# A change to a kernel

A Trainium2 kernel in Tile. Each change is traced through the code before it is run; then its result is given, and at the end why.

## The inputs

From the reference program:

~~~python
D_MODEL = 1024
BATCH = 1
SEQ = 1024
DEPTH = 1
NSA_HEADS = 8
NSA_KV_HEADS = 2
NSA_HEAD_DIM = 64
NSA_GROUP = NSA_HEADS // NSA_KV_HEADS
NSA_WIDTH = NSA_HEADS * NSA_HEAD_DIM
NSA_KV_WIDTH = NSA_KV_HEADS * NSA_HEAD_DIM
CMP_BLOCK = 32
CMP_STRIDE = 16
CMP_HIDDEN = 256
SEL_BLOCK = 64
N_SELECT = 8
WINDOW = 512
QUERY_BLOCK = 64
GDN_HEADS = 4
GDN_HEAD_DIM = 128
GDN_WIDTH = GDN_HEADS * GDN_HEAD_DIM
GDN_CONV = 4
GDN_CHUNK = 64
MIX_WIDTH = NSA_WIDTH + GDN_WIDTH
D_FF = 2816
FFN_CONV = 3
EPS = 1e-6
SPLIT_SIZES = (NSA_WIDTH, 6 * NSA_KV_WIDTH, 3 * NSA_HEADS, 3 * GDN_WIDTH, GDN_WIDTH, GDN_HEADS, GDN_HEADS)
IN_WIDTH = sum(SPLIT_SIZES)
SPLIT_POINTS = tuple(int(v) for v in np.cumsum(SPLIT_SIZES)[:-1])
kernel_name = "hymba_nsa_gdn_convffn"
_drawn_inputs = setup_inputs
def setup_inputs(seed: int = 0) -> dict:
    key = jax.random.key(seed)
    ks = jax.random.split(key, 24)
    L = DEPTH
    f32 = jnp.float32
    nrm = lambda k, shape, scale: jax.random.normal(k, shape, f32) * scale
    dt = jnp.exp(jax.random.uniform(ks[13], (L, GDN_HEADS), f32, np.log(1e-3), np.log(1e-1)))
    return {
        "x": nrm(ks[0], (BATCH, SEQ, D_MODEL), 1.0),
        "norm_mix": 1.0 + nrm(ks[1], (L, D_MODEL), 0.02),
        "w_in": nrm(ks[2], (L, D_MODEL, IN_WIDTH), D_MODEL ** -0.5),
        "cmp_pos_k": nrm(ks[3], (L, CMP_BLOCK, NSA_HEAD_DIM), 0.1),
        "cmp_pos_v": nrm(ks[4], (L, CMP_BLOCK, NSA_HEAD_DIM), 0.1),
        "cmp_k_w1": nrm(ks[5], (L, CMP_BLOCK * NSA_HEAD_DIM, CMP_HIDDEN), (CMP_BLOCK * NSA_HEAD_DIM) ** -0.5),
        "cmp_k_b1": nrm(ks[6], (L, CMP_HIDDEN), 0.01),
        "cmp_k_w2": nrm(ks[7], (L, CMP_HIDDEN, NSA_HEAD_DIM), CMP_HIDDEN ** -0.5),
        "cmp_v_w1": nrm(ks[8], (L, CMP_BLOCK * NSA_HEAD_DIM, CMP_HIDDEN), (CMP_BLOCK * NSA_HEAD_DIM) ** -0.5),
        "cmp_v_b1": nrm(ks[9], (L, CMP_HIDDEN), 0.01),
        "cmp_v_w2": nrm(ks[10], (L, CMP_HIDDEN, NSA_HEAD_DIM), CMP_HIDDEN ** -0.5),
        "nsa_norm": 1.0 + nrm(ks[11], (L, NSA_WIDTH), 0.02),
        "gdn_conv": nrm(ks[12], (L, GDN_CONV, 3 * GDN_WIDTH), GDN_CONV ** -0.5),
        "gdn_a_log": jnp.log(jax.random.uniform(ks[14], (L, GDN_HEADS), f32, 1.0, 16.0)),
        "gdn_dt_bias": dt + jnp.log(-jnp.expm1(-dt)),
        "gdn_norm": 1.0 + nrm(ks[15], (L, GDN_HEAD_DIM), 0.02),
        "w_out": nrm(ks[16], (L, MIX_WIDTH, D_MODEL), MIX_WIDTH ** -0.5),
        "norm_ffn": 1.0 + nrm(ks[17], (L, D_MODEL), 0.02),
        "ffn_up": nrm(ks[18], (L, D_MODEL, 2 * D_FF), D_MODEL ** -0.5),
        "ffn_conv": nrm(ks[19], (L, FFN_CONV, 2 * D_FF), FFN_CONV ** -0.5),
        "ffn_down": nrm(ks[20], (L, D_FF, D_MODEL), D_FF ** -0.5),
        "norm_final": 1.0 + nrm(ks[21], (D_MODEL,), 0.02),
    }
def setup_inputs(seed=0):
    import zlib
    import numpy as np
    out = dict(_drawn_inputs(seed))
    spreads = {}
    factors = {'cmp_pos_k': 2.844,
     'cmp_k_b1': 8.0,
     'cmp_v_b1': 5.808,
     'nsa_norm': 4.494,
     'gdn_norm': 8.0,
     'norm_ffn': 4.633,
     'norm_final': 2.748}
    for name, (base, spread) in spreads.items():
        noise = np.random.default_rng([zlib.crc32(name.encode()), seed]).standard_normal(out[name].shape)
        drawn = base * np.exp(spread * noise) if base else spread * noise
        out[name] = jnp.asarray(drawn.astype(out[name].dtype))
    for name, factor in factors.items():
        out[name] = (out[name] * factor).astype(out[name].dtype)
    return out
~~~

## The kernel

This version passes the check below. Parts that the changes do not touch are left out, as marked.

~~~python
from contextlib import ExitStack
import numpy as np
import concourse.bass as bass
import concourse.tile as tile
from concourse import mybir
from concourse._compat import with_exitstack
F32 = mybir.dt.float32
F32R = mybir.dt.float32r
BF16 = mybir.dt.bfloat16
AF = mybir.ActivationFunctionType
ALU = mybir.AluOpType
AX = mybir.AxisListType
PSUM = bass.MemoryType.PSUM
DRAM = bass.MemoryType.DRAM
P = 128
# ... lines 16 to 21 left out
EPS = 1e-6
NEG = -1.0e30
# ... lines 24 to 72 left out
def interleave(gens, part=None):
    live = [[0, n, g] for g, n in gens]
    while live:
        e = min(live, key=lambda e: (e[0] + 0.5) / e[1])
        e[0] += 1
        if next(e[2], live) is live or (e[2] is part and e[0] >= e[1]):
# ... lines 79 to 84 left out
def split_weight(K, src, n=1024, low=None, pool=None, tags=("wh", "wl"), bufs=None, wr=None):
# ... lines 86 to 90 left out
    nc.scalar.activation(wh, raw, AF.Copy)
# ... lines 92 to 100 left out
def rsqrt_col(K, out, in_, n, scale, bias):
    nc = K.nc
    nc.vector.tensor_scalar(out=out, in0=in_, scalar1=scale, scalar2=bias, op0=ALU.mult, op1=ALU.add)
    nc.gpsimd.tensor_tensor(out=out, in0=out, in1=K.mhalf[:, 0:n], op=ALU.pow)
def norm_transpose(K, tiles, get_tile, put, pool, psum, tag, banks, xtile=None):
    nc = K.nc
    xs = {}
    ps = {}
# ... lines 109 to 132 left out
def norm_one(K, xt, pool, psum, put):
    xn = pool.tile([P, DM], F32, name="nt_xn", tag="nt_xn", bufs=5)
    norm_tile(K, xt, xn, pool)
    for k0 in range(0, NK, 4):
        ps = psum.tile([P, 4, P], F32, name="nt_ps", tag="px")
        for k in range(4):
            K.nc.tensor.transpose(ps[:, k, :], xn[:, (k0 + k) * P:(k0 + k + 1) * P], K.ident)
        for k in range(4):
            put(k0 + k, ps[:, k, :])
def put_parts(K, h, l, ps, g):
    K.nc.scalar.activation(h, ps, AF.Copy, scale=g)
    K.nc.vector.scalar_tensor_tensor(out=l, in0=ps, scalar=g, in1=h.bitcast(F32), op0=ALU.mult, op1=ALU.subtract)
def proj_block(K, w, b):
    wh, wl = w
    ps = K.pp.tile([P, 512], F32, name="proj_ps", tag="proj")
# ... lines 148 to 151 left out
def gdn_gates(K, b, tp, psum):
# ... lines 153 to 156 left out
    nc.scalar.activation(sg, K.G[:, tt, 0:28], AF.Exp, scale=-1.0)
# ... lines 158 to 164 left out
    nc.scalar.activation(y, ax, AF.Exp, scale=-1.0)
# ... lines 166 to 184 left out
    ps = psum.tile([P, 4, 16], F32, name="g_ps", tag="ga", bufs=1)
# ... lines 186 to 196 left out
    ps = K.pg.tile([P, 4, P], F32, name="tr_ps", tag="ga", bufs=1)
# ... lines 198 to 201 left out
    return K.gt.tile([P, P], F32, name="junk", tag="junk")
def gdn_pre(K, p):
# ... lines 204 to 210 left out
    for t in (2 * p, 2 * p + 1):
# ... lines 212 to 223 left out
        for h in range(4):
            nc.vector.tensor_tensor_reduce(out=B[:, h], in0=kk[:, h, 0, :], in1=K.dmask, op0=ALU.mult, op1=ALU.add,
                                           scale=1.0, scalar=EPS, accum_out=sm[:, 0, h:h + 1])
# ... lines 227 to 280 left out
def gdn_solve(K, t, st):
# ... lines 282 to 291 left out
    for c in range(2):
# ... lines 293 to 296 left out
        nc.scalar.activation(qs[64 * c + 32:64 * c + 64], qps[r], AF.Copy)
# ... lines 298 to 311 left out
    nc.scalar.activation(vv, ups, AF.Copy)
    nc.vector.tensor_copy(wq[:, :, 0:64], wps[:, :, 0:64])
    nc.scalar.activation(wq[:, :, 192:256], wps[:, :, 64:128], AF.Copy)
    st.u = vv
def gdn_scan(K, t, st):
# ... lines 317 to 323 left out
    for c in range(2):
# ... lines 325 to 330 left out
        nc.scalar.activation(o[r], m[ro], AF.Copy)
# ... lines 332 to 337 left out
        K.S = S
# ... lines 339 to 342 left out
def gdn_out(K, t, st):
# ... lines 344 to 352 left out
    ps = K.pg.tile([P, 4, P], F32, name="ot_ps", tag="gb", bufs=2)
# ... lines 354 to 360 left out
    nc.scalar.activation(mg[:, :, 0:P], mx, AF.Copy)
    nc.gpsimd.tensor_tensor(out=mg[:, :, P:2 * P], in0=mx, in1=mg[:, :, 0:P].bitcast(F32), op=ALU.subtract)
    nc.sync.dma_start(K.d_mix[t], st.wq)
def seven(K, o, D, T, bank, rows, order, sums):
# ... lines 365 to 368 left out
    def product(ps, a, b, first=True):
# ... lines 370 to 372 left out
    def copy(out, ps):
        nc.scalar.activation(out, ps, AF.Copy)
# ... lines 375 to 391 left out
    copy(fa[:, t1], x)
def pair_sums(K, ra, rb, ss, split):
    nc = K.nc
    def comb(out, x, y, op):
        nc.vector.tensor_tensor(out=out, in0=x, in1=y, op=op)
    a11, a12, a21, a22 = ra[:, 0:512], ra[:, 512:], rb[:, 0:512], rb[:, 512:]
    o1 = split(ra, 0)
    s2, s3 = ss[:, 0:512], ss[:, 512:]
    comb(s3, a11, a21, ALU.subtract)
    comb(a21, a21, a22, ALU.add)
    comb(s2, a21, a11, ALU.subtract)
    o2 = split(ss, 1)
    o3 = split(rb, 2)
    comb(a12, a12, s2, ALU.subtract)
    return (*o1, *o2, *o3, *split(a12, 3))
def both_parts(K, pool, tags, src, eng, n=1024):
    nc = K.nc
    h = pool.tile([P, n], F32R, name="op_h", tag=tags[0], bufs=tags[2])
    nc.scalar.activation(h, src, AF.Copy)
    l = pool.tile([P, n], F32R, name="op_l", tag=tags[1], bufs=tags[2])
    K.last_split = eng.tensor_tensor(out=l, in0=src, in1=h.bitcast(F32), op=ALU.subtract)
    return [(h[:, c:c + 512], l[:, c:c + 512]) for c in range(0, n, 512)]
def conv_tiles(K, T, wp):
    nc, A = K.nc, K.A
    D = [[(K.hH[:, k, t], K.hL[:, k, t]) for k in ks] for ks, t in
         ((range(4), slice(0, 512)), (range(4, 8), slice(0, 512)), (range(4, 8), slice(512, 1024)))]
    with ExitStack() as st:
        rp = st.enter_context(K.tc.tile_pool(name="rows", bufs=1))
        pp = st.enter_context(K.tc.tile_pool(name="pcv", bufs=2, space=PSUM))
        bank = lambda n: pp.tile([P, 512], F32, name="cv_ps", tag=n)
        def load(pool, ct, bufs):
            w = pool.tile([P, DM], F32, name="w_raw", tag="raw", bufs=bufs)
            nc.sync.dma_start(w, A["w_gdn"][ct])
            return w
        def split(src, j):
            if j % 2:
                return both_parts(K, wp, ("oh", "ol", 2), src, nc.vector, 1024 if j == 1 else 512)
            return both_parts(K, K.wp, ("wh", "wl", 2), src, nc.vector if j else nc.gpsimd)
        def prepare(ct):
            ra, rb = load(K.wr, ct, 2), load(wp, ct + 1, 1)
            return pair_sums(K, ra, rb, wp.tile([P, DM], F32, name="ss", tag="ss"), split)
        def convolve(ct, row):
            tap = lambda j: K.vec[:, V_GCONV + ct * 4 + j:V_GCONV + ct * 4 + j + 1]
            acc = rp.tile([P, SEQ], F32, name="cv_acc", tag="cv_acc")
            nc.scalar.activation(acc, row[:, 3:], AF.Copy, scale=tap(3))
            for j in (2, 1, 0):
                nc.vector.scalar_tensor_tensor(out=acc, in0=row[:, j:j + SEQ], scalar=tap(j), in1=acc,
                                               op0=ALU.mult, op1=ALU.add)
            nc.scalar.activation(row[:, 3:], acc, AF.Silu)
            nc.sync.dma_start(K.d_kqv[:, (1, 0, 2)[ct // 4], ct % 4, :], row[:, 3:])
        ops = [prepare(0)]
        for ct in range(0, 12, 2):
            rows = [rp.tile([P, 3 + SEQ], F32, name="row", tag="row", bufs=4) for _ in range(2)]
            for r in rows:
                nc.gpsimd.memset(r[:, 0:3], 0.0)
            seven(K, ops.pop(), D, T, bank, rows, (0, 1), lambda: ops.append(prepare(ct + 2)) if ct < 10 else None)
            for n in range(2):
                convolve(ct + n, rows[n])
def value_block(K, tiles, ws, pool, psum):
    nc = K.nc
    for i in tiles:
        ps = psum.tile([P, 288], F32, name="vg_ps", tag="vg")
        tok = slice(i * P, (i + 1) * P)
        terms = []
        for k in range(NK):
            wh, wl = ws[k // 3]
            s = slice((k % 3) * 288, (k % 3) * 288 + 288)
            terms.append((K.hH[:, k, tok], K.hL[:, k, tok], wh[:, s], wl[:, s]))
        mm3(nc, ps, terms)
        vs = pool.tile([P, 256], F32, name="vs", tag="vs")
        nc.scalar.activation(vs, ps[:, 0:256], AF.Copy)
        nc.sync.dma_start(K.d_v[:, i, :], vs)
        nc.vector.tensor_copy(K.G[:, i, :], ps[:, 256:288])
def value_weights(K, pool, j):
    nc = K.nc
    n = min(3, NK - 3 * j) * 288
    return split_weight(K, K.A["w_vg"][:, j * 864:j * 864 + n], n, nc.gpsimd if j else nc.vector, pool, ("vh", "vl"), 3, pool)
def z_tile(K, h):
    nc = K.nc
    w = split_weight(K, K.A["w_z"][h])
# ... lines 472 to 478 stand in the diff
    K.pp = ctx.enter_context(tc.tile_pool(name="pp", bufs=2, space=PSUM))
    hp = ctx.enter_context(tc.tile_pool(name="hT", bufs=1, side="right"))
    K.hH = hp.tile([P, NK, SEQ], F32R, name="hH")
    K.hL = hp.tile([P, NK, SEQ], F32R, name="hL")
    tmp = ExitStack()
    tp = tmp.enter_context(tc.tile_pool(name="tsum", bufs=1, side="right"))
    b12, t2 = ([tp.tile([P, 512], F32, name=f"{n}{k}") for k in range(4)] for n in ("b12", "t2"))
    def put_late(k, ps):
        g = gain(k)
        put_parts(K, K.hH[:, k, 512:1024], K.hL[:, k, 512:1024], ps, g)
        if k < 4:
            nc.scalar.activation(b12[k], ps, AF.Copy, scale=g)
        else:
            nc.vector.scalar_tensor_tensor(out=t2[k - 4], in0=ps, scalar=g, in1=b12[k - 4], op0=ALU.mult,
                                           op1=ALU.subtract)
    def sums():
        def split(j, k, src, eng):
            h, l = T[j][k]
            nc.scalar.activation(h, src, AF.Copy)
            eng.tensor_tensor(out=l, in0=src, in1=h.bitcast(F32), op=ALU.subtract)
        def add(out, x, k, t, op):
            for y in (K.hH, K.hL):
                nc.vector.tensor_tensor(out=out, in0=x, in1=y[:, k, t].bitcast(F32), op=op)
                x = out
        t0 = slice(0, 512)
        for k in range(4):
            split(2, k, t2[k], nc.vector)
            add(t2[k], t2[k], k, t0, ALU.add)
            add(b12[k], b12[k], k, t0, ALU.subtract)
            split(1, k, t2[k], nc.vector)
            split(0, k, b12[k], nc.gpsimd)
            nc.vector.tensor_tensor(out=t2[k], in0=K.hH[:, 4 + k, t0].bitcast(F32), in1=t2[k], op=ALU.subtract)
            nc.vector.tensor_tensor(out=t2[k], in0=t2[k], in1=K.hL[:, 4 + k, t0].bitcast(F32), op=ALU.add)
            split(3, k, t2[k], nc.gpsimd)
    with ExitStack() as st:
        px = st.enter_context(tc.tile_pool(name="px", bufs=4, space=PSUM))
        pv = st.enter_context(tc.tile_pool(name="pv", bufs=2, space=PSUM))
        xp = st.enter_context(tc.tile_pool(name="xp", bufs=1, side="right"))
        def get_x(i):
            xt = xp.tile([P, DM], F32, name="xt", tag="xt", bufs=4)
            nc.sync.dma_start(xt, A["x"][i * P:(i + 1) * P, :])
            return xt
        vw = st.enter_context(tc.tile_pool(name="vw", bufs=3, side="right"))
        vsp = st.enter_context(tc.tile_pool(name="vs", bufs=2, side="right"))
        xs, ws = [], []
        nc.sync.dma_start(K.ident, A["consts"][:, 0:P])
        for n in "xvwxwwxxc":
            if n == "x":
                xs.append(get_x(len(xs)))
            elif n == "w":
                ws.append(value_weights(K, vw, len(ws)))
            elif n == "v":
                nc.sync.dma_start(K.vec, A["vec"])
            else:
                load_constants(K)
        wt = pv.tile([P, 288], F32, name="warm", tag="vg")
        for _ in range(17):
            nc.tensor.matmul(wt[:, 0:P], K.ones, K.ones, start=True, stop=True)
        gain = lambda k: K.vec[:, V_NMIX + k:V_NMIX + k + 1]
        for i in range(4):
            norm_one(K, xs[i], xp, px, lambda k, ps: put_parts(
                K, K.hH[:, k, i * P:(i + 1) * P], K.hL[:, k, i * P:(i + 1) * P], ps, gain(k)))
            value_block(K, [i], ws, vsp, pv)
        norm_transpose(K, range(4, 8), get_x, put_late, xp, px, "px", 4)
        value_block(K, range(4, 8), ws, vsp, pv)
    pairs = ctx.enter_context(ExitStack())
    mkT = lambda j: pairs.enter_context(tc.tile_pool(name=f"T{j}", bufs=1))
    T = [[tuple(p.tile([P, 512], F32R, name=f"T{n}{j}{k}") for n in "hl") for k in range(4)]
         for j in range(4) for p in [mkT(j)]]
    cw = pairs.enter_context(tc.tile_pool(name="cw", bufs=1))
    with ExitStack() as st:
        K.scr = st.enter_context(tc.tile_pool(name="scz", bufs=2, side="right"))
        gp = st.enter_context(tc.tile_pool(name="gate", bufs=1, side="right"))
        gps = st.enter_context(tc.tile_pool(name="pgate", bufs=1, space=PSUM))
        z_tile(K, 0)
# ... lines 554 to 563 stand in the diff
    with ExitStack() as st:
        K.scr = st.enter_context(tc.tile_pool(name="scr", bufs=2))
        K.pg = st.enter_context(tc.tile_pool(name="pg", bufs=2, space=PSUM))
        K.ps = st.enter_context(tc.tile_pool(name="psc", bufs=1, space=PSUM))
        mk = lambda n, b: st.enter_context(tc.tile_pool(name=n, bufs=b, side="right"))
        K.gw, K.gl, K.gp, K.gs, K.gt, gx = (mk(*a) for a in (("gw", 4), ("gl", 2), ("gp", 4), ("gsm", 1), ("gt", 1),
                                                             ("gx", 1)))
        K.Zx = []
        for i in range(2):
            K.Zx.append(gx.tile([P, 4, P], F32, name=f"Zx{i}"))
        K.zt = gx.tile([P, 4, 32], F32, name="zt")
        K.qs = gx.tile([P, 4, 32], F32, name="qs")
        for tl in K.Zx + [K.qs]:
            nc.gpsimd.memset(tl, 0.0)
        S = K.gt.tile([P, 4, P], F32, name="S", tag="S", bufs=2)
        nc.vector.memset(S, 0.0)
        K.S = S
        cp = mk("cmp", 1)
        fill = interlaced(K, cp)
        with tc.high_priority(offset=1200):
            sts = []
            pair = lambda p: [(K, t, sts[t]) for t in (2 * p, 2 * p + 1) if 0 <= t < NT]
            for p in range(-2, NT // 2):
                if p + 2 < NT // 2:
                    sts += gdn_pre(K, p + 2)
                    gdn_blocks(K, p + 2)
                for a in pair(p + 1):
                    gdn_scale(*a)
                for a in pair(p + 1):
                    gdn_solve(*a)
                for a in pair(p):
                    gdn_scan(*a)
                for a in pair(p):
                    gdn_out(*a)
        for _ in fill:
            pass
    mk = lambda n, b, **kw: K.lctx.enter_context(tc.tile_pool(name=n, bufs=b, **kw))
    kp, vp, K.aq = mk("ks", 1), mk("vst", 1), mk("aq", 2)
    K.kst = [[kp.tile([P, SEQ], F32R, name=f"kst{w}{g}") for g in range(2)] for w in range(2)]
    for w, g in ((1, 0), (0, 0), (1, 1), (0, 1)):
        nc.sync.dma_start(K.kst[w][g].bitcast(F32), K.d_ks[:, w, g, :])
    K.vst = vp.tile([P, NT, 2, 2, P], F32R, name="vst")
    K.cat = vp.tile([P, C_END - C_WM], F32, name="cat")
    nc.sync.dma_start(K.cat, A["consts"][:, C_WM:])
    K.masks = vp.tile([P, 2, P], BF16, name="masks")
    for n, src in enumerate((K.ident, K.cat[:, 512:640])):
        nc.gpsimd.tensor_copy(K.masks[:, n], src)
    vr = ctx.enter_context(tc.tile_pool(name="vraw", bufs=4, side="right"))
    for j in range(4):
        raw = vr.tile([P, 2, 2, 2, 64], F32, name="v_raw", tag="v_raw")
        nc.sync.dma_start(raw.rearrange("p t b g d -> p t (b g d)"), K.d_v[:, 2 * j:2 * j + 2, :])
        d = slice(2 * j, 2 * j + 2)
        nc.scalar.activation(K.vst[:, d, :, :, 0:64], raw, AF.Copy)
        nc.gpsimd.tensor_tensor(out=K.vst[:, d, :, :, 64:128], in0=raw, in1=K.vst[:, d, :, :, 0:64].bitcast(F32),
                                op=ALU.subtract)
    K.q0 = [query_parts(K, i) for i in ORDER[:2]]
# ... lines 620 to 627 stand in the diff
        yield
def evac_q(K, c):
    nc = K.nc
    w = split_weight(K, K.A["w_q"][c])
    for b in range(2):
        ps = proj_block(K, w, b)
        qh = K.scr.tile([P, 512], F32R, name="q_h", tag="cv_th")
        nc.scalar.activation(qh, ps, AF.Copy, scale=0.125)
        ql = K.scr.tile([P, 512], F32R, name="q_l", tag="cv_acc")
        nc.vector.scalar_tensor_tensor(out=ql, in0=ps, scalar=0.125, in1=qh.bitcast(F32), op0=ALU.mult, op1=ALU.subtract)
        for n, q in enumerate((qh, ql)):
            nc.sync.dma_start(K.d_q[:, c, 4 * b:4 * b + 4, n, :], q.bitcast(F32).rearrange("p (t i) -> p t i", i=P))
def evac_k(K, which):
    nc = K.nc
    w = split_weight(K, K.A["w_ks"][which])
    for b in range(2):
        ps = proj_block(K, w, b)
        for g in range(2):
            ks = K.scr.tile([P, 512], F32R, name="k_hl", tag="cv_th")
            src = ps[64 * g:64 * g + 64, :]
            nc.scalar.activation(ks[0:64], src, AF.Copy)
            nc.vector.tensor_tensor(out=ks[64:128], in0=src, in1=ks[0:64].bitcast(F32), op=ALU.subtract)
            nc.sync.dma_start(K.d_ks[:, which, g, b * 512:(b + 1) * 512], ks.bitcast(F32))
def compress(K, which, pool):
    nc, A = K.nc, K.A
    w = split_weight(K, A["w_kc"][which])
    T = pool.tile([P, 8, 130], F32, name="cmp_T", tag="cmp_T", bufs=1)
    for b in range(2):
        ps = proj_block(K, w, b)
        for h in range(2):
            v = ps[64 * h:64 * h + 64, :].rearrange("p (n m r) -> p r m n", m=8, r=2)
            for r in range(2):
                o = T[64 * r:64 * r + 64, :, 64 * h + 32 * b:64 * h + 32 * b + 32]
                if r == 0:
                    nc.scalar.activation(o, v[:, r], AF.Copy)
                else:
                    nc.vector.tensor_copy(o, v[:, r])
    pos = K.vec[:, V_POS + 16 * which:V_POS + 16 * which + 16]
    nc.gpsimd.tensor_copy(T[:, :, 128:130], pos.rearrange("p (m r) -> p m r", r=2))
    x = pool.tile([P, 2, P], F32, name="cmp_x", tag="cmp_x", bufs=1)
    bias = pool.tile([P, 2], F32, name="cmp_b", tag="cmp_b", bufs=1)
    th = pool.tile([P, 2, P], F32, name="cmp_t", tag="cmp_t", bufs=1)
    for j in range(2):
        yield
        hp = K.pp.tile([P, 129], F32, name="cmp_ps", tag="proj")
        for o in range(2):
            w1 = K.wr.tile([P, 8, P], F32, name="w1_raw", tag="raw")
            nc.sync.dma_start(w1, A["w1"][which, j, :, o])
            for m in range(8):
                nc.tensor.matmul(hp, w1[:, m, :], T[:, m, o:o + 129], start=(o + m == 0), stop=(o + m == 8))
        xj, tj = x[:, j, :], th[:, j, :]
        b1 = K.vec[:, V_B1 + 2 * which + j:V_B1 + 2 * which + j + 1]
        nc.vector.tensor_tensor(out=bias[:, j:j + 1], in0=hp[:, 128:129], in1=b1, op=ALU.add)
        nc.vector.tensor_scalar(out=xj, in0=hp[:, 0:128], scalar1=bias[:, j:j + 1], scalar2=None, op0=ALU.add)
        nc.scalar.activation(tj, xj, AF.Square)
        nc.vector.tensor_scalar(out=tj, in0=tj, scalar1=0.044715, scalar2=1.0, op0=ALU.mult, op1=ALU.add)
        nc.vector.tensor_tensor(out=tj, in0=tj, in1=xj, op=ALU.mult)
        nc.scalar.activation(tj, tj, AF.Tanh, scale=0.7978845608028654)
        nc.vector.scalar_tensor_tensor(out=xj, in0=tj, scalar=1.0, in1=xj, op0=ALU.add, op1=ALU.mult)
    w2 = pool.tile([P, 2, 64], F32, name="w2", tag="w2", bufs=1)
    nc.sync.dma_start(w2, A["w2"][which])
    if which == 0:
        kp = K.pp.tile([64, P], F32, name="kc_ps", tag="proj")
        for j in range(2):
            nc.tensor.matmul(kp, w2[:, j, :], x[:, j, :], start=(j == 0), stop=(j == 1))
        for h in range(2):
            src = kp[:, 64 * h:64 * h + 64]
            nc.scalar.activation(K.kc[0:64, h], src, AF.Copy, scale=0.5)
            nc.vector.scalar_tensor_tensor(out=K.kc[64:128, h], in0=src, scalar=0.5, in1=K.kc[0:64, h].bitcast(F32),
                                           op0=ALU.mult, op1=ALU.subtract)
    else:
        for h in range(2):
            vp = K.pp.tile([64, 64], F32, name="vc_ps", tag="proj")
            for j in range(2):
                nc.tensor.matmul(vp, x[:, j, 64 * h:64 * h + 64], w2[:, j, :], start=(j == 0), stop=(j == 1))
            for d in (slice(0, 64), slice(64, 128)):
                nc.scalar.activation(K.vc[d, h, 0:64], vp, AF.Copy, scale=0.5)
                nc.vector.scalar_tensor_tensor(out=K.vc[d, h, 64:128], in0=vp, scalar=0.5,
                                               in1=K.vc[0:64, h, 0:64].bitcast(F32), op0=ALU.mult, op1=ALU.subtract)
def query_parts(K, i):
    q = K.aq.tile([P, 2, 4, 2, P], F32R, name="qT", tag="qT")
    for par in range(2):
        for half in range(2):
            K.nc.sync.dma_start(q[64 * half:64 * half + 64, par].bitcast(F32), K.d_q[64 * par:64 * par + 64, :, i])
    return q
def select(K, i, g, q, U):
# ... lines 714 to 728 left out
    for h in range(4):
        nm = nmax[:, 0, h:h + 1]
        nc.vector.tensor_tensor_reduce(out=pc[:, h, :], in0=sc[:, h, :], in1=cmask, op0=ALU.add, op1=ALU.min,
                                       scale=-1.0, scalar=-NEG, accum_out=nm)
        nc.scalar.activation(pc[:, h, :], pc[:, h, :], AF.Exp, scale=-1.0, bias=nm, accum_out=sums[:, 0, h:h + 1])
# ... lines 734 to 737 left out
    scale = lambda eng, f: eng.tensor_tensor(out=pc, in0=pc, in1=bc(f, 2, 64), op=ALU.mult)
    if i < 4:
        nc.vector.tensor_tensor(out=fac[:, 0, :], in0=fac[:, 0, :], in1=gates[:, 0, :], op=ALU.mult)
        scale(nc.vector, fac[:, 0, :])
    else:
        scale(nc.vector, fac[:, 0, :])
# ... lines 744 to 766 left out
        scale(nc.gpsimd, gates[:, 0, :])
    U.pc = pc
    yield
def scores(K, i, g, U):
# ... lines 771 to 774 left out
    def branch(which, lo, hi, h, parts):
# ... lines 776 to 784 left out
        c0 = lo
        nch = (n + 511) // 512
        step = (n // P + nch - 1) // nch * P if not which else 512
        while c0 < hi:
            c1 = min(hi, c0 + step)
            ps = K.p_s.tile([P, c1 - c0], F32, name="s_ps", tag="s")
            ks = K.kst[0 if which else 1][g]
            nc.tensor.matmul(ps, qH(h), ks[:, c0:c1], start=True, stop=False)
            diag = which and i >= 4 and c1 == hi
            nc.tensor.matmul(ps, qL(h), ks[:, c0:c1], start=False, stop=True)
            if diag:
                nc.tensor.matmul(ps[:, c1 - c0 - P:], K.masks[:, 0], K.masks[:, 1], start=False, stop=True,
                                 skip_group_check=True)
            for (a, b, m) in parts:
                a, b = max(a, c0), min(b, c1)
                if a >= b:
                    continue
                o, ii, mm = p[:, a - lo:b - lo], ps[:, a - c0:b - c0], m(a, b)
# ... lines 803 to 805 left out
                nc.vector.tensor_tensor_reduce(out=o, in0=ii, in1=mm, op0=ALU.add, op1=ALU.min, scale=-1.0,
                                               scalar=(-NEG if first else nm), accum_out=nm)
                first = False
            c0 = c1
        nc.scalar.activation(p, p, AF.Exp, scale=-1.0, bias=nm, accum_out=sums[:, 2 - which, h:h + 1])
# ... lines 811 to 835 left out
def values(K, i, g, U):
# ... lines 837 to 844 left out
    for n, (src, v, kk) in enumerate(jobs):
# ... lines 846 to 849 left out
        nc.scalar.activation(ph[0:kk], pt[0:kk], AF.Copy)
# ... lines 851 to 860 left out
    if i < 4:
        lo_ = K.apl.tile([64, 4, P], F32, name="po_s", tag="po_s", bufs=1)
        nc.scalar.activation(lo_, po[64:128], AF.Copy)
# ... lines 864 to 868 left out
    for j in range(2):
        nc.scalar.activation(hh[:, j], po[64 * j:64 * j + 64], AF.Copy)
# ... lines 871 to 873 left out
def nsa_norm(K, i, o):
# ... lines 875 to 880 left out
    ps = K.p_s.tile([P, 1], F32, name="nrm_ps", tag="s")
# ... lines 882 to 888 left out
    nc.tensor.matmul(rp, K.ones, dg, start=True, stop=True)
    rs = K.an.tile([P, P], F32, name="rs", tag="rs")
    nc.scalar.activation(rs, rp, AF.Copy)
# ... lines 892 to 913 left out
def out_nsa(K):
    nc = K.nc
    for i in ORDER[:EARLY]:
        tok = slice(i * P, (i + 1) * P)
        mh = K.og.tile([P, 4, 2 * P], F32R, name="mg", tag="mg", bufs=2)
        nc.scalar.activation(mh[:, :, 0:P], K.mix[:, :, tok], AF.Copy)
# ... lines 920 to 930 left out
def phase_attend(K, ctx):
# ... lines 932 to 939 left out
    qs = list(K.q0)
# ... lines 941 to 970 left out
def phase_out(K):
    nc, tc, A = K.nc, K.tc, K.A
    with ExitStack() as st:
# ... lines 974 to 977 left out
        for b, tiles in HALVES:
            for i in tiles:
# ... lines 980 to 986 left out
                cast = nc.scalar.activation(mh, K.mix[:, :, tok], AF.Copy)
# ... lines 988 to 1007 left out
def norm_second(K):
    nc, tc = K.nc, K.tc
    K.T = [None] * 4
    for j in (1, 2, 0, 3):
        h3 = K.late_pools.enter_context(tc.tile_pool(name=f"h3{j}", bufs=1))
        K.T[j] = [tuple(h3.tile([P, 512], F32R, name=f"t{n}{j}{k}") for n in "hl") for k in range(4)]
    K.us = K.late_pools.enter_context(tc.tile_pool(name="us", bufs=4, side="right"))
    st = ExitStack()
    sp = st.enter_context(tc.tile_pool(name="sums", bufs=1, side="right"))
    px = st.enter_context(tc.tile_pool(name="pn3", bufs=4, space=PSUM))
    b12, s1 = [None] * 4, [None] * 4
    scr = lambda n, bufs: sp.tile([P, 512], F32, name=n, tag=n, bufs=bufs)
    def split(j, k, src):
        h, l = K.T[j][k]
        nc.scalar.activation(h, src, AF.Copy)
        (nc.vector if j == 1 else nc.gpsimd).tensor_tensor(out=l, in0=src, in1=h.bitcast(F32), op=ALU.subtract)
# ... lines 1024 to 1026 left out
    def put(k, ps):
        g = K.vec[:, V_NFFN + k:V_NFFN + k + 1]
        if k < 4:
            put_parts(K, *K.T[3][k], ps, g)
            b12[k] = scr("b12", 4)
            nc.scalar.activation(b12[k], ps, AF.Copy, scale=g)
# ... lines 1033 to 1035 left out
        s2 = s1[k] = scr("s1", 4)
        nc.vector.scalar_tensor_tensor(out=s2, in0=ps, scalar=g, in1=b12[k], op0=ALU.mult, op1=ALU.subtract)
    norm_transpose(K, HALVES[1][1], lambda j: K.x1[j], put, K.fw, px, "px", 4, lambda j: row_tile(K, 4 + j))
    def late():
        for k in range(4):
            split(2, k, s1[k])
            add(b12[k], b12[k], 0, k, ALU.subtract, ALU.subtract)
            split(0, k, b12[k])
            add(s1[k], s1[k], 0, k, ALU.add, ALU.add)
            split(1, k, s1[k])
        st.close()
    def late3(gps):
        for k in range(4):
# ... lines 1049 to 1053 left out
            with tc.issue_after(gps.ins):
                split(3, k, w)
    K.late, K.late3 = late, late3
# ... lines 1057 to 1063 left out
def phase_up(K, ctx):
    nc, tc, A = K.nc, K.tc, K.A
    fw, fp = K.fw, K.fp
    t0, t1 = (slice(2 + 512 * b, 514 + 512 * b) for b, _ in HALVES)
# ... lines 1068 to 1071 left out
    def split(src, eng, n=1024):
        return both_parts(K, K.us, ("oh", "ol", 4), src, eng, n)
    D, T = K.D, K.T
    def product(ps, a, b, first=True):
# ... lines 1076 to 1079 left out
    def copy(out, ps):
        nc.scalar.activation(out, ps, AF.Copy)
# ... lines 1082 to 1086 left out
    def plain(f):
        rg, ru = load(K.wr, A["w_up"][f]), load(K.wr, A["w_up"][NFF + f])
        fg, fu = rows()
        with tc.issue_after(K.gate.ins):
            o = split(rg, nc.gpsimd) + split(ru, nc.gpsimd)
# ... lines 1092 to 1103 left out
    def prepare(f):
        rg, ru = load(K.wr, A["w_up"][f]), load(K.fw2, A["w_up"][NFF + f])
        ss = K.fw2.tile([P, DM], F32, name="ss", tag="ss", bufs=1)
        return pair_sums(K, rg, ru, ss, lambda src, j: split(src, nc.vector if j else nc.gpsimd, 512 if j == 3 else 1024))
    def convolve(f, fg, fu):
        ga = row_tile(K, 0)
        acc = row_tile(K, 7)
        for ct, raw, a in ((f, fg, ga), (NFF + f, fu, acc)):
            tap = lambda j: K.vec[:, V_FCONV + ct * 3 + j:V_FCONV + ct * 3 + j + 1]
            nc.scalar.activation(a, raw[:, 2:], AF.Copy, scale=tap(2))
# ... lines 1114 to 1116 left out
            if a is ga:
                nc.scalar.activation(a, a, AF.Silu)
# ... lines 1119 to 1148 left out
def phase_down(K, ctx, out):
# ... lines 1150 to 1155 left out
    b11, b21, b12, b22 = quarters = [{} for _ in range(4)]
    sizes = [(q, js) for q in range(4) for js in pairs]
    sizes.insert(8, sizes.pop(11))
    for n, (q, js) in enumerate(sizes):
        if n in (0, 4, 9, 13, 17):
            bp = mk(f"db{n}")
        quarters[q][js.start] = bp.tile([P, js.stop - js.start, 512], F32, name=f"b{q}_{js.start}")
# ... lines 1163 to 1172 left out
    def parts(n, b, js):
        m = js.stop - js.start
        raw = K.wr.tile([P, 2, 512], F32, name="a_raw", tag="raw")[:, 0:m]
        K.raw_load = nc.sync.dma_start(raw, K.d_a[n][:, js])
# ... lines 1177 to 1179 left out
        nc.scalar.activation(ah, raw, AF.Copy)
        nc.gpsimd.tensor_tensor(out=al, in0=raw, in1=ah.bitcast(F32), op=ALU.subtract)
        nc.scalar.activation(bh, b[js.start], AF.Copy)
# ... lines 1183 to 1194 left out
    def product(n, b, ps, first, before=None):
# ... lines 1196 to 1266 left out
    K.wr = ctx.enter_context(tc.tile_pool(name="wr", bufs=2, side="right"))
    ep = ctx.enter_context(tc.tile_pool(name="early", bufs=1, side="right"))
    cp = K.lctx.enter_context(tc.tile_pool(name="const", bufs=1))
    K.cst = cp.tile([P, C_WM - P], F32, name="cst")
    K.vec = fp.tile([P, V_END], F32, name="vec")
    K.hv = cp.tile([P, 8], F32, name="hv")
    K.ident = ep.tile([P, P], F32, name="ident")
    K.gmask = K.cst[:, C_GM - P:C_GM - P + 64]
    K.dmask = K.cst[:, C_DM - P:C_DM - P + 64]
    K.zinit = K.cst[:, C_ZI - P:C_ZI - P + 256].rearrange("p (a i) -> p a i", a=8)
    K.mhalf = fp.tile([P, 8], F32, name="mhalf")
    nc.vector.memset(K.mhalf, -0.5)
    K.phalf = cp.tile([P, 8], F32, name="phalf")
    nc.vector.memset(K.phalf, 0.5)
    K.G = cp.tile([P, NT, 32], F32, name="G")
    K.sig = cp.tile([P, NT, 28], F32, name="sig")
    for n in ("g", "eg", "egd"):
        setattr(K, n, cp.tile([P, 32], F32, name=n))
    K.kc = cp.tile([P, 2, 64], F32R, name="kc")
    K.vc = cp.tile([P, 2, P], F32R, name="vc")
    K.ones = ep.tile([P, P], F32, name="ones")
    nc.vector.memset(K.ones, 1.0)
    K.egl = cp.tile([P, 2, 32], F32, name="egl")
    dp = ctx.enter_context(tc.tile_pool(name="dram", bufs=1, space=DRAM))
    K.d_kqv = dp.tile([P, 3, 4, SEQ], F32, name="d_kqv")
    K.d_q = dp.tile([P, 4, NT, 2, P], F32, name="d_q")
    K.d_z_act = dp.tile([P, 4, SEQ], F32, name="d_z_act")
    K.d_mix = dp.tile([NT, P, 4, 2 * P], F32, name="d_mix")
    K.d_x1 = dp.tile([NT, P, DM], F32, name="d_x1")
    K.d_a = [dp.tile([P, NFF // 2, 512], F32, name=f"d_a{i}") for i in range(7)]
    K.d_ks = dp.tile([P, 2, 2, SEQ], F32, name="d_ks")
    K.d_v = dp.tile([P, NT, 256], F32, name="d_v")
    K.d_eg = dp.tile([32, P], F32, name="d_eg")
    K.d_blk = [dp.tile([2, 4, 4, 32, 32], F32, name=f"d_blk{i}") for i in range(2)]
    K.d_z = [dp.tile([2, 4, 4, 32, 32], F32, name=f"d_z{i}") for i in range(2)]
@with_exitstack
def tile_hymba(ctx: ExitStack, tc: tile.TileContext, A, out):
    K = Ctx()
    K.nc, K.tc, K.A = tc.nc, tc, A
# ... lines 1306 to 1316 left out
        K.late_pools = ctx.enter_context(ExitStack())
        mk = lambda n: K.late_pools.enter_context(tc.tile_pool(name=n, bufs=1))
        h2, K.fw = [mk(f"h2{j}") for j in range(3)], mk("fw")
        K.x1 = [None] * NT
        K.D = [[(h2[j].tile([P, 512], F32R, name=f"dh{j}{k}"), h2[j].tile([P, 512], F32R, name=f"dl{j}{k}"))
                for k in range(4)] for j in range(3)]
        phase_out(K)
    K.up_psum = ctx.enter_context(ExitStack())
    K.fp = K.up_psum.enter_context(tc.tile_pool(name="fup", bufs=1, space=PSUM))
# ... lines 1326 to 1329 left out
def lay_out(inp):
# ... lines 1331 to 1334 left out
    cols = lambda c0, n: w[:, :, c0:c0 + n]
    tiles = lambda c0, n: np.stack([cols(c0 + i * P, P).reshape(P, NK * P) for i in range(n)])
# ... lines 1337 to 1380 left out
~~~

## The check

Each version is built for the chip and then run in the instruction-level simulator with its race detector on. The run must end, and the outputs must be finite and agree with the reference within bounds. A version can fail by a data race, a semaphore race, a deadlock, NaN or inf, wrong values, a read of memory that it has not written, or a refusal by the build. The simulator fills memory that was never written with NaN and refuses most reads of bytes that still belong to an earlier tile. Tile gives a tile its slot at its first write; tiles of one tag take their slots in the order in which the code first writes them, while other ready work may be reordered; a deadlock over slots is found when the kernel is built. The race detector takes semaphore waits and drains, with what follows from them, as order. Queue order serves between TensorE's matmuls and transposes, except in the row-tile case below; on another engine it does not order a compute instruction's write after an earlier compute instruction's read, whatever the distance. It also counts as data races, when nothing orders them, two engines on one PSUM bank and 32-partition quadrant, reads included; two matmuls from different row tiles of one tiling mode into one bank and quadrant; and two Pool instructions in which different Q7 cores both read or both write the same 16 partitions, the cores being counted from each operand's start partition. A wait on an engine's compute instruction covers its earlier compute instructions. Most reads of SBUF or PSUM bytes last written under another tensor's name are refused, padding included.

## Change 1, to the kernel above

~~~diff
--- before.py
+++ after.py
@@ -472,7 +472,13 @@
     for b in range(2):
         ps = proj_block(K, w, b)
         th = K.scr.tile([P, 512], F32, name="z_th", tag="cv_th")
-        nc.scalar.activation(th, ps, AF.Silu)
+        if h < 2:
+            nc.scalar.activation(th, ps, AF.Silu)
+        else:
+            half = K.scr.tile([P, 512], F32, name="z_x", tag="cv_acc")
+            nc.scalar.activation(half, ps, AF.Copy, scale=0.5)
+            nc.scalar.activation(th, ps, AF.Tanh, scale=0.5)
+            nc.vector.scalar_tensor_tensor(out=th, in0=th, scalar=1.0, in1=half, op0=ALU.add, op1=ALU.mult)
         nc.sync.dma_start(K.d_z_act[:, h, b * 512:(b + 1) * 512], th)
 def phase_in(K, ctx):
     nc, tc, A = K.nc, K.tc, K.A
@@ -554,10 +560,7 @@
         for b in range(2):
             gdn_gates(K, b, gp, gps)
         sums()
-        for w in range(2):
-            evac_k(K, w)
-        for h in range(1, 4):
-            z_tile(K, h)
+        z_tile(K, 1)
     tmp.close()
     conv_tiles(K, T, cw)
     pairs.close()
@@ -620,8 +623,12 @@
     K.wo = out_weights(K, 0)
 def interlaced(K, pool):
     blocks = [compress(K, which, pool) for which in range(2)]
-    for step in "q0 c0 q1 c0 c0 q2 c1 q3 c1 c1".split():
-        if step[0] == "q":
+    for step in "z2 z3 k0 c0 q0 c0 c0 k1 q1 c1 q2 c1 c1 q3".split():
+        if step[0] == "z":
+            z_tile(K, int(step[1]))
+        elif step[0] == "k":
+            evac_k(K, int(step[1]))
+        elif step[0] == "q":
             evac_q(K, int(step[1]))
         else:
             next(blocks[int(step[1])], None)
~~~

### Trace

1. The diff, hunk by hunk.
   - `z_tile`: for h of 2 and 3, `AF.Silu` becomes a Copy into `half` (tag "cv_acc"), a Tanh into `th` (tag "cv_th") and a VectorE combine. The store to `K.d_z_act[:, h, ...]` is unchanged.
   - `phase_in`: both `evac_k` calls and `z_tile` for h = 2 and 3 leave the block before `conv_tiles`. `z_tile(K, 1)` stays.
   - `interlaced`: the step string becomes "z2 z3 k0 c0 q0 c0 c0 k1 q1 c1 q2 c1 c1 q3", with branches for z and k. It touches PSUM tag "proj", the weight tags, `K.scr`, `d_z_act` and `d_ks`.

2. Is the new arithmetic SiLU? `half` = 0.5x and `th` = tanh(0.5x), and the combine gives (tanh(x/2) + 1)·0.5x. Since sigmoid(x) = (1 + tanh(x/2))/2, that is x·sigmoid(x). At x = 2 it gives (0.7616 + 1)·1 = 1.7616, and 2·sigmoid(2) = 1.7616. The value is right.

3. Are the operands legal and ordered? `ps` is [P, 512] fp32, 2048 bytes, one bank. Both ScalarE reads of it are SBUF-bound outputs from PSUM. The VectorE combine takes `th` and `half`, two fp32 SBUF tensors starting at partition 0, so the start quadrants match. `out=th` coincides with `in0=th` element for element. The Tanh to VectorE edge and the Copy to VectorE edge are tile dependencies that receive semaphores. The DMA waits on the VectorE write of `th`. This closes.

4. Do the slots turn over? For h = 2, b = 0 takes a cv_th and a cv_acc slot, and b = 1 takes the second of each, with `bufs=2` in pool "scr". For h = 3, b = 0 reuses the first pair. Its `th` waits for the store of h = 2, b = 0, and its `half` waits for that combine. Both predecessors need nothing later, so no cycle forms. `evac_q` already has a 512-column fp32r tile on each tag, 2048 bytes per partition, so neither tag grows here.

5. Does the step string complete both compress generators? `compress` yields at j = 0 and at j = 1, so three `next` calls are needed. The string has c0 three times and c1 three times. The first c0 call builds `cmp_T`, the second does j = 0 and stops at the next yield, and the third does j = 1 and the w2 part. q0 to q3, k0, k1, z2 and z3 each appear once. No work is dropped.

6. Does moving `evac_k` break a reader of `d_ks`? The visible reader is `nc.sync.dma_start(K.kst[w][g].bitcast(F32), K.d_ks[:, w, g, :])`, traced after `for _ in fill: pass`. By then k0 and k1 have written `d_ks[:, 0]` and `d_ks[:, 1]`, with b = 0 columns 0:512 and b = 1 columns 512:1024. The read follows the writes and is ordered by them. This closes.

7. Are the sources of the moved projections still live? `K.hH` and `K.hL` come from `hp`, entered on `ctx`, and `evac_q` reads the same projections inside fill. `tmp.close()` ends `tsum` only, and `pairs.close()` ends the T tiles and `cw`. `K.scr` is rebound to the new "scr" pool, which is open until the end of the `with`. This closes.

8. Who reads `d_z_act`, and when is that traced relative to z2 and z3? `fill = interlaced(K, cp)` only creates a generator; no statement of its body runs at that call. The loop over p from -2 to 3 then traces `gdn_pre`, `gdn_blocks`, `gdn_scale`, `gdn_solve`, `gdn_scan` and `gdn_out`. `fill` is a local name, passed to none of these, and no `next(fill)` stands in the loop. The first advance is `for _ in fill: pass`, after the whole p loop.

9. Running the loop: p = -2 prepares pair 0, p = -1 prepares pair 1 and solves pair 0, and p = 0 calls `gdn_out` for t = 0 and 1. The last trip, p = 3, calls it for t = 6 and 7. Only then does z2 issue the writes of `d_z_act[:, 2, 0:512]` and `[:, 2, 512:1024]`, followed by z3.

10. Could the gate be applied later than `gdn_out`? The load of `d_z_act` is in left-out lines. The printed lines of `gdn_out` make `mg[:, :, 0:P]` from `mx` and the second half as `mx` minus that part, then `nc.sync.dma_start(K.d_mix[t], st.wq)`. `d_mix` is [NT, P, 4, 2P], so it holds high and low parts of a finished operand. An elementwise gate must precede such a split, so `mx` is already gated. The natural reader is `gdn_out`, or an earlier stage of the same t, for all four heads.

11. Can high or low priority rescue that order? The tile dependencies come from access history in traced order. A read traced first and a write traced later form a write-after-read edge, so the write of heads 2 and 3 must follow the reads. `tc.high_priority(offset=1200)` moves ready work and does not reverse such an edge. Before the change, all four heads were written before `conv_tiles`. Now heads 0 and 1 are, through `z_tile(K, 0)` and `z_tile(K, 1)`, while heads 2 and 3 of `d_z_act` hold no written bytes when t = 0 reads them.

12. Is it a race or a deadlock instead? The late writes are ordered after the reads by the recorded edge, so there is no unordered pair. The reads do not wait for the late writes, so there is no cycle. What remains is a read of never-written DRAM, on every schedule. If the simulator let it through, the NaN fill would pass through `mx`, `d_mix` and the output projection.

13. Weighing: steps 2 to 7 close. Steps 8 to 12 leave one fault, certain wherever the gate load sits inside the p loop, which the `mg` split requires. The expected first failure is the read of unwritten `d_z_act[:, 2:4, ...]` by the GDN output of the first tiles, with NaN as the alternative label for the same cause.

Verdict before the run: it reads memory that it has not written, or goes out of bounds (chance of passing: 4 in 100).

### Result

The version produced NaN or inf.

~~~text
NonfiniteError: d_z_act_89 has 32768 nan elements, 50%
~~~

## Trying a fix

Steps 8 to 11 found this: z2 and z3 are traced after the p loop. One tile of `d_z_act` over four heads has 128·4·128 = 65536 elements; heads 2 and 3 are the 32768, 50%. Both must be traced before the first `gdn_pre`.

~~~diff
--- before.py
+++ after.py
@@ -584,4 +584,6 @@
         cp = mk("cmp", 1)
         fill = interlaced(K, cp)
+        for _ in range(2):
+            next(fill)
         with tc.high_priority(offset=1200):
             sts = []
~~~

Each `next(fill)` runs one step up to the `yield`, so the two calls trace z2 and z3, and the later loop resumes at k0. Every GDN load of `d_z_act` now follows all four heads' writes. The z steps need nothing from GDN, so no slot cycle should form, and no pool grows. The remaining risk is a left-out use of the scratch tags or a fault hidden behind the NaN, such as one in the moved `evac_k`; it looks small. Chance of passing: 88 in 100.

The patched version passed the check.

The run confirms that tracing z2 and z3 before the p loop cures the fault; the patched version was not run on a chip. The late position of those two steps is given up, while the rest of `fill` stays behind the loop. "Both must be traced before the first `gdn_pre`" says more than the printed code shows: they need only precede the first reader, whose load is in left-out lines and may or may not stand in `gdn_pre`. That the count is one token tile's load is likewise inferred.

## Why change 1 failed

Tile takes its dependencies from accesses in traced order, so a read traced first cannot wait for a store traced later. The place of the store in that order is set by the rule for Python generators: a body runs only when it is advanced. Before the change, `for h in range(1, 4):` traced the stores ahead of `conv_tiles`.

A chip would be harmed too: the same order gates heads 2 and 3 with whatever the HBM held (not run).

The trace in hindsight. The cause was right, but the label was not. Steps 8, 9 and 11 decided it, and they hold: nothing advances `fill` inside the p loop, and priority does not reverse an edge.

Step 13 is wrong only in its label, with NaN "as the alternative label": the run reported the NaN fill of `d_z_act_89`.

Step 10 rested on left-out lines, inferring the gate load from the split of `mx`. The patched version only traces z2 and z3 ahead of the p loop and passes, so a reader is traced inside that loop. Which statement loads the gate is still unprinted.

To carry over. When work that writes a tile, in DRAM or on the chip, moves into a lazily advanced generator, find the first `next` or loop that runs each step, and check that the write is traced before the first read of what it writes.
